# A change to a kernel

A Trainium2 kernel in Tile. Each change is traced through the code before it is run; then its result is given, and at the end why.

## The inputs

From the reference program:

~~~python
D_MODEL = 1024
BATCH = 1
SEQ = 1024
DEPTH = 2
RNN_WIDTH = 1024
RNN_BLOCKS = 16
RNN_CONV = 4
LRU_C = 8.0
NSA_HEADS = 16
NSA_KV_HEADS = 4
HEAD_DIM = 64
GQA_REP = NSA_HEADS // NSA_KV_HEADS
CMP_BLOCK = 32
CMP_STRIDE = 16
CMP_HIDDEN = 128
SLC_BLOCK = 64
SLC_TOPK = 4
WINDOW = 256
Q_CHUNK = 64
FORCE_BONUS = 1.0e4
ROPE_THETA = 500000.0
ROPE_DIM = HEAD_DIM // 4
SC_WIDTH = D_MODEL
SC_CONV = 3
D_FF = 2816
FFN_CONV = 3
EPS = 1e-6
NEG = -1e30
AB_SPLITS = (RNN_WIDTH, RNN_WIDTH, NSA_HEADS * HEAD_DIM) + (NSA_KV_HEADS * HEAD_DIM,) * 6 + (3 * NSA_HEADS,)
AB_IN = sum(AB_SPLITS)
AB_MIX = RNN_WIDTH + NSA_HEADS * HEAD_DIM
kernel_name = 'hybrid_rglru_nsa_shortconv_trunk'
~~~

The reference program's inputs, by name, type and shape:

~~~text
x: float32 [1, 1024, 1024]
c: float32 [1, 1024]
mod_w: float32 [2, 1024, 6144]
mod_b: float32 [2, 6144]
norm_mix_pre: float32 [2, 1024]
norm_mix_post: float32 [2, 1024]
norm_ffn_pre: float32 [2, 1024]
norm_ffn_post: float32 [2, 1024]
ab_w_in: float32 [1, 1024, 4656]
ab_conv_w: float32 [1, 4, 1024]
ab_conv_b: float32 [1, 1024]
lru_w_r: float32 [1, 16, 64, 64]
lru_b_r: float32 [1, 1024]
lru_w_i: float32 [1, 16, 64, 64]
lru_b_i: float32 [1, 1024]
lru_lam: float32 [1, 1024]
cmp_pe_k: float32 [1, 32, 64]
cmp_pe_v: float32 [1, 32, 64]
cmp_wk1: float32 [1, 2048, 128]
cmp_wk2: float32 [1, 128, 64]
cmp_wv1: float32 [1, 2048, 128]
cmp_wv2: float32 [1, 128, 64]
ab_w_out: float32 [1, 2048, 1024]
sc_w_in: float32 [1, 1024, 3072]
sc_conv_w: float32 [1, 3, 1024]
sc_conv_b: float32 [1, 1024]
sc_w_out: float32 [1, 1024, 1024]
ffn_w_gate: float32 [2, 1024, 2816]
ffn_w_up: float32 [2, 1024, 2816]
ffn_conv_w: float32 [2, 3, 2816]
ffn_conv_b: float32 [2, 2816]
ffn_w_down: float32 [2, 2816, 1024]
~~~

## The kernel

This version passes the check below. Parts that the changes do not touch are left out, as marked.

~~~python
import math
from contextlib import ExitStack
import itertools
import numpy as np
import concourse.bass as bass
import concourse.tile as tile
from concourse import mybir
from concourse._compat import with_exitstack
FT = mybir.dt.float32
FR = mybir.dt.float32r
BF = mybir.dt.bfloat16
AF = mybir.ActivationFunctionType
OP = mybir.AluOpType
# ... lines 14 to 17 left out
D = 1024
# ... lines 19 to 22 left out
FF = 2816
NF = FF // 128
# ... lines 25 to 28 left out
EPS = 1e-6
# ... lines 30 to 44 left out
def _unit_order():
# ... lines 46 to 48 left out
    for k in range(8):
        order += [("modk", k, h) for h in range(2)]
        order += [("ab", j) for j, after in zip((24, 25, 36), (1, 2, 3)) if after == k]
    later = mod(0, 2, 4, 3)
    ab = [("ab", 28), ("ab", 29), ("k1", 0), ("k1", 1)]
    ab += [("ab", j) for j in (26, 27, 32)] + [("v1", 0), ("v1", 1)]
    ab += [("ab", j) for j in (33, 16, 17, 18, 19, 20, 21, 22, 23, 34, 35)]
    ab += [("ab", 0), ("ab", 8)]
    for j in range(7):
        ab += [("ab", j + 1), ("lru", j), ("ab", 9 + j)]
    ab += [("lru", 7), ("ab", 30), ("ab", 31)]
    for n, u in enumerate(ab):
        order.append(u)
        if u[0] == "ab" and later and n > 0:
            order.append(later.pop(0))
# ... lines 64 to 66 left out
    def out(kind, n):
        for th in range(2):
            order.extend(kind + (dh, fp) for dh in range(2) for fp in range(n // 2))
    def ffn(i, mods):
        for f in range(NF):
            order.extend([("fg", i, f), ("fu", i, f)])
            for _ in range(2 if f % 8 == 7 else 1):
                if mods and f > 0:
                    order.append(mods.pop(0))
        order.extend(mods)
        out(("fd", i), NF)
    ffn(0, mod(0, 5) + mod(1, 1, 0))
    mods = mod(1, 2, 4, 3)
    for c in range(4):
        for us in ((8 + 2 * c, 16 + 2 * c), (9 + 2 * c, 17 + 2 * c), (2 * c, 2 * c + 1)):
            order.extend(("sc", u) for u in us)
            if c > 0 or us[0] > 8:
                order.extend(mods.pop(0) for _ in range(2))
# ... lines 85 to 89 left out
UNIT_AT = {u: i for i, u in enumerate(dict.fromkeys(UNITS))}
GATES = ("ab", 36)
# ... lines 92 to 96 left out
class K:
# ... lines 98 to 102 left out
    def pool(self, name, bufs=1, **kw):
        return self.tc.tile_pool(name=name, bufs=bufs, reuse_waits="tile", **kw)
# ... lines 105 to 107 left out
    def pool_sub(self, out, a, b):
        self.nc.gpsimd.tensor_tensor(out, a, b, op=OP.subtract)
# ... lines 110 to 127 left out
    def w_pump(self, ahead):
        upto = min(len(UNITS), self.w_next + ahead)
        while True:
            moved = False
            while self.w_dma_n < len(UNITS) and self.w_room():
# ... lines 133 to 142 left out
            while self.w_split_n < upto and self.w_split_n < self.w_dma_n:
# ... lines 144 to 153 left out
                st = self.w_st.pop(i)
                if UNITS[i] == GATES:
                    h3, s3 = (x.rearrange("p (k n) -> p k n", n=128) for x in (hi, st))
                    self.nc.scalar.copy(h3[:, :, :64], s3[:, :, :64])
                    self.pool_sub(h3[:, :, 64:], s3[:, :, :64], h3[:, :, :64].bitcast(FT))
# ... lines 159 to 163 left out
                self.nc.scalar.copy(hi, st)
                for c in (slice(0, 512), slice(512, 1024)):
                    self.pool_sub(lo[:, c], st[:, c], hi[:, c].bitcast(FT))
# ... lines 167 to 182 left out
    def w_free(self, i, pump=0):
        if _is_raw(UNITS[i]):
            self.w_done.add(i)
            self.w_st.pop(i)
        else:
            self.w_hl.pop(i)
# ... lines 189 to 191 left out
    def mod_unit(self, i, v, k):
# ... lines 193 to 200 left out
        if k == 7:
            macc = self.macc
            def columns():
                m = self.psbig().rearrange("p a (b n) -> p (a b) n", n=128)
# ... lines 205 to 209 left out
            self.mod_due.append(columns)
    def mods_here(self, limit=99):
        n = 0
        while n < limit and self.w_next < len(UNITS) and _is_mod(UNITS[self.w_next]):
            self.mod_unit(*UNITS[self.w_next][1:])
            n += 1
            if n % 8 == 5 and self.mod_due:
                self.mod_due.pop()()
        if self.mod_due:
            self.mod_due.pop()()
    def mod_col(self, gain, i, v):
        c = self.p_sm.tile([128, 8], FT, name="rowc", bufs=2)
        self.nc.vector.scalar_tensor_tensor(c, self.modc[:, i, v * 8:v * 8 + 8], 1.0, self.col(gain, 0, 8), op0=OP.add, op1=OP.mult)
        return c
    def row(self, out, gain, i, v):
        nc = self.nc
        c = self.mod_col(gain, i, v)
        for h in range(2):
            ps = self.ps1()
            for k in range(4):
                nc.tensor.transpose(ps[:, k * 128:(k + 1) * 128], c[:, 4 * h + k:4 * h + k + 1].to_broadcast([128, 128]), self.ident)
            nc.scalar.copy(out[:, h * 512:(h + 1) * 512], ps)
    def rstd(self, x, junk):
        nc = self.nc
        v = self.p_sm.tile([128, 1], FT, name="rs_v", bufs=8)
        nc.scalar.activation(junk, x, AF.Square, accum_out=v)
        nc.vector.tensor_scalar(v, v, 1.0 / D, EPS, op0=OP.mult, op1=OP.add)
        r = self.p_sm.tile([128, 1], FT, name="rs_r", bufs=8)
        nc.gpsimd.tensor_tensor(r, v, self.mhalf, op=OP.pow)
        return r
    def bnd1(self, tt, rowG, src, dst, x, last=False):
        nc = self.nc
        s = slice(tt * 128, (tt + 1) * 128)
        nc.sync.dma_start(x, src[s, :])
        y = self.y[tt]
        r = self.rstd(y, self.junk())
        nc.vector.tensor_tensor(y, y, rowG, op=OP.mult)
        nc.vector.scalar_tensor_tensor(x, y, r, x, op0=OP.mult, op1=OP.add)
        nc.sync.dma_start(dst[s, :], x)
        if not last:
            r = self.rstd(x, self.junk())
            nc.scalar.activation(y, x, AF.Copy, scale=r)
    def proj(self, w, ps, m=128, halves=(0, 1)):
        hi, lo = w
# ... lines 254 to 260 left out
    def split(self, hi, lo, x, eng="pool", act=True):
        if act:
            self.nc.scalar.copy(hi, x)
        else:
            self.nc.vector.tensor_copy(hi, x)
        if eng == "pool":
            self.pool_sub(lo, x, hi.bitcast(FT))
        else:
            self.nc.vector.tensor_tensor(lo, x, hi.bitcast(FT), op=OP.subtract)
    def y_tile(self, n, name="y"):
        return self.p_y.tile([128, 1024], FT, name=name, tag=f"y{n}")
    def run(self):
        nc, tc, ctx, aps = self.nc, self.tc, self.ctx, self.aps
        self.p_c = ctx.enter_context(tc.tile_pool(name="const", bufs=1))
        self.p_sm = ctx.enter_context(tc.tile_pool(name="small", bufs=2))
# ... lines 276 to 283 left out
        self.mhalf = self.p_c.tile([128, 1], FT, name="mhalf")
        nc.vector.memset(self.mhalf, -0.5)
# ... lines 286 to 288 left out
        self.d_x = [self.p_d.tile([T, D], FT, name=f"d_x{i}") for i in range(3)]
# ... lines 290 to 294 left out
        self.d_act = [self.p_d.tile([n, 128, T], FT, name=f"d_act{i}") for i, n in enumerate((NF, 8, NF))]
# ... lines 296 to 309 left out
    def mixer_ab_in(self, es, es_kv):
# ... lines 311 to 317 left out
        self.psbig = lambda: p_ps.tile([128, 2, 512], FT, name="mm")
        self.ps1 = lambda: p_ps.tile([128, 2, 512], FT, name="mm")[:, 0, :]
# ... lines 320 to 325 left out
        with self.pool("wkA0") as p:
            xs = []
            xt = p.tile([128, 8, T], FT, name="xt")
            self.new_macc = lambda v: self.p_sm.tile([128, D], FT, name="macc", bufs=1)
            self.p_w0, self.n0 = p, 2
            for tt in range(NT):
                xs.append(p.tile([128, D], FT, name="xs", bufs=8))
# ... lines 333 to 339 left out
            xps = [self.psbig() for _ in range(3)]
            mps = self.psbig()
# ... lines 342 to 344 left out
            opened, ks, mas, wait = {}, [], {}, []
            def x_tile(tt):
                x = xs[tt]
                r = self.rstd(x, h_lo[:, tt, :])
# ... lines 349 to 355 left out
                nc.scalar.copy(xt[:, :, tt * 128:(tt + 1) * 128], psf)
            def mod_k(k, h, ui, w):
# ... lines 358 to 379 left out
                wait.append(k)
            def h_k(k):
                sc, sh = A[:, k:k + 1], self.modc[:, 0, k:k + 1]
                hf = p.tile([128, D], FT, name="xs", bufs=8)
                nc.scalar.activation(h_hi[:, k, :], xt[:, k, :], AF.Identity, scale=sc, bias=sh)
                nc.scalar.activation(hf, xt[:, k, :], AF.Identity, scale=sc, bias=sh)
                for s in (slice(0, 512), slice(512, 1024)):
                    self.pool_sub(h_lo[:, k, s], hf[:, s], h_hi[:, k, s].bitcast(FT))
                ks.append(k)
                for want in opened:
                    part(want, k)
            def part(want, k):
# ... lines 392 to 396 left out
                for n, (st, mv, m) in enumerate(parts):
# ... lines 398 to 400 left out
            def next_unit():
# ... lines 402 to 405 left out
                else:
                    opened[u] = (ui, w, self.psbig())
                    for k in ks:
# ... lines 409 to 411 left out
            while UNITS[self.w_next][0] == "modk" or len(opened) < 3:
                while len(wait) > 1:
                    h_k(wait.pop(0))
                next_unit()
            while wait:
                h_k(wait.pop(0))
# ... lines 418 to 421 left out
        nc.scalar.activation(spt[:, 1], spt[:, 0], AF.Exp, scale=-1.0)
# ... lines 423 to 445 left out
        def later(n, f):
            due.append((self.tick + n, next(seq), f))
# ... lines 448 to 454 left out
        def unit(want, m=128):
            ui, w = self.w_get(want)
            ps = self.psbig()
# ... lines 458 to 460 left out
        def step():
# ... lines 462 to 480 left out
        def kc_unit(b, t):
            if t == 0:
                kcs[b] = []
                for e in range(2):
                    x = kcp.tile([128, NG, KCW], FR, name=f"kc{e}")
                    nc.vector.tensor_copy(x[:, :, T - 1:], z[:, None, :KCW - T + 1].to_broadcast([128, NG, KCW - T + 1]))
                    kcs[b].append(x)
            hi, lo = kcs[b]
            if b == 0:
                ui, _, ps = opened[("ab", 24 + t)]
                self.w_free(ui)
            else:
                ps = unit(("ab", 26 + t))
            for s in range(2):
                for o in range(2):
                    src = flat(ps)[64 * s:64 * s + 64, o:]
                    r = slice(64 * o, 64 * o + 64)
                    g = 2 * t + s
                    nc.scalar.copy(hi[r, g, :T - o], src)
                    nc.vector.tensor_tensor(lo[r, g, :T - o], src, hi[r, g, :T - o].bitcast(FT), op=OP.subtract)
            step()
        def compress(b):
            kc = kcs[b]
            us = [self.w_get(("k1" if b == 0 else "v1", i)) for i in range(2)]
            ps = self.psbig()
# ... lines 506 to 528 left out
            def second():
                ps = self.psbig()
                if b == 0:
                    hi, lo = w2["wk2"]
                    o = ps[:, 0, :256]
                    for n, (st, m) in enumerate(((hi, gh), (hi, gl_), (lo, gh))):
                        nc.tensor.matmul(o, st, m, start=(n == 0), stop=(n == 2))
                    o = o.rearrange("p (g n) -> p g n", g=NG)
                    for s in range(2):
                        r = slice(64 * s, 64 * s + 64)
                        nc.scalar.copy(bdk[0][r, :, r], o[r])
                        nc.vector.tensor_tensor(bdk[1][r, :, r], o[r], bdk[0][r, :, r].bitcast(FT), op=OP.subtract)
                else:
                    hi, lo = w2["wv2"]
                    for g in range(NG):
                        sl = slice(g * 64, g * 64 + 64)
                        for n, (st, m) in enumerate(((gh, hi), (gh, lo), (gl_, hi))):
                            nc.tensor.matmul(ps[:64, 0, sl], st[:, sl], m, start=(n == 0), stop=(n == 2))
                    o = ps[:64, 0, :256].rearrange("p (g n) -> p g n", g=NG)
                    for r in (slice(0, 64), slice(64, 128)):
                        nc.scalar.copy(vcmp[r, :, 0], o)
                        nc.vector.tensor_tensor(vcmp[r, :, 1], o, vcmp[r, :, 0].bitcast(FT), op=OP.subtract)
            return second
        def k_unit(b, t):
            ps = unit(("ab", (28 if b == 0 else 32) + t))
            hi, lo = big("t1", FR), big("t2", FR)
            nc.scalar.copy(hi, flat(ps))
            nc.vector.tensor_tensor(lo, flat(ps), hi.bitcast(FT), op=OP.subtract)
            for e, x in enumerate((hi, lo)):
                for s in range(2):
                    nc.sync.dma_start(self.d_k[b, 2 * t + s, e], x[64 * s:64 * s + 64].bitcast(FT))
            step()
# ... lines 561 to 563 left out
        ui, _, ps = opened[GATES]
        self.w_free(ui)
        gl, g2 = big("t4"), big("t6")
        nc.scalar.copy(g2[:64], flat(ps)[64:])
        nc.vector.tensor_tensor(gl[:64], flat(ps)[:64], g2[:64], op=OP.add)
        nc.scalar.activation(gl[:64], gl[:64], AF.Sigmoid)
        def gates_t():
            ps = self.psbig()
            for tt in range(NT):
                nc.tensor.transpose(ps[:, 0, tt * 64:(tt + 1) * 64], gl[:64, tt * 128:(tt + 1) * 128], self.ident[:64, :64])
            nc.scalar.copy(gates, ps[:, 0, :].rearrange("p (t c) -> p t c", c=64)[:, :, :48])
        later(3, gates_t)
        step()
# ... lines 577 to 591 left out
        def rope(rows, n):
            xs = []
            for x in range(2):
                a = rp.tile([128, T], FT, name=f"ra{x}")
                b = rp.tile([128, T], FT, name="ru")
                nc.sync.dma_start(a[:n], rows(x, 0))
                nc.sync.dma_start(b[:n], rows(x, 1))
                self.pool_add(a[:n], a[:n], b[:n])
                xs.append(a)
            c, s = cs[:n, 0], cs[:n, 1]
            for x in range(2):
# ... lines 603 to 606 left out
                nc.vector.tensor_tensor(t[:n], t[:n], u[:n], op=OP.subtract if x == 0 else OP.add)
# ... lines 608 to 610 left out
                nc.sync.dma_start(rows(x, 0), hi[:n].bitcast(FT))
                nc.sync.dma_start(rows(x, 1), lo[:n].bitcast(FT))
# ... lines 613 to 616 left out
        def q_cmp(j, qh, ql):
            g = j // 2
            ps = self.psbig()
# ... lines 620 to 625 left out
            nc.scalar.copy(sT, flat(ps))
            def trans():
                ps = self.psbig()
# ... lines 629 to 639 left out
                nc.vector.tensor_tensor(s3, s3, mx[:, :, None].to_broadcast([128, 16, NCMP]), op=OP.subtract)
# ... lines 641 to 656 left out
                dst = self.d_pg[g, :, :, 2 * (j % 2):2 * (j % 2) + 2, :].rearrange("t p s n -> p t (s n)")
                nc.sync.dma_start(dst, pg.rearrange("p (t n) -> p t n", t=NT))
# ... lines 659 to 685 left out
        for j in range(8):
            ps = unit(("ab", 16 + j))
            hi, lo = big("t1", FR), big("t2", FR)
            nc.scalar.activation(hi, flat(ps), AF.Copy, scale=0.125)
            nc.vector.scalar_tensor_tensor(lo, flat(ps), 0.125, hi.bitcast(FT), op0=OP.mult, op1=OP.subtract)
            for b, x in enumerate((hi, lo)):
# ... lines 692 to 694 left out
            step()
        def flush():
            while due:
# ... lines 698 to 700 left out
        def v_unit(b, t, vt, mk_vx):
            ps = unit(("ab", (30 if b == 0 else 34) + t))
            nc.scalar.copy(vt, flat(ps))
            def v_t():
                ps = self.psbig()
# ... lines 706 to 708 left out
                src = psf.rearrange("p t (g d) -> p g t d", g=2)
                for gg in range(2):
                    vx = mk_vx().rearrange("p (t e d) -> p t e d", t=NT, e=2)
                    nc.scalar.copy(vx[:, :, 0, :], src[:, gg])
                    nc.vector.tensor_tensor(vx[:, :, 1, :], src[:, gg], vx[:, :, 0, :].bitcast(FT), op=OP.subtract)
                    nc.sync.dma_start(self.d_v[b, 2 * t + gg], vx.rearrange("p t e d -> p (t e d)").bitcast(FT))
            later(2-b, v_t)
            step()
# ... lines 717 to 725 left out
        def conv(j):
            ps = unit(("ab", j))
# ... lines 728 to 730 left out
            nc.scalar.activation(xc, X, AF.Identity, scale=cw(3), bias=self.col("ab_cb", j))
# ... lines 732 to 735 left out
            step()
            return xc, xh, xl
        def gate(j):
            ps = unit(("ab", 8 + j))
            gg = big("t4")
            nc.scalar.activation(gg, flat(ps), AF.Gelu_apprx_tanh)
            step()
            return gg
        def rnn(j, xc, xh, xl, gg):
# ... lines 745 to 749 left out
            for e, bias in enumerate(("b_r", "b_i")):
                ps = self.psbig()
                w = slice(128 * e, 128 * e + 128)
                for n, (st, mv) in enumerate(((bh, xh), (bh, xl), (bl, xh))):
# ... lines 754 to 757 left out
                gt.append(t)
            r, i = gt
            th = big("t7")
            nc.scalar.activation(th, r, AF.Tanh, scale=sp8[:, 1, j:j + 1])
            a = r
            nc.scalar.activation(a, r, AF.Exp, scale=sp8[:, 0, j:j + 1])
            w = big("t8")
            nc.scalar.activation(w, a, AF.Square)
# ... lines 766 to 775 left out
        nxt = conv(0), gate(0)
        for j in range(7):
            (x, gg), x1 = nxt, conv(j + 1)
            rnn(j, *x, gg)
            nxt = x1, gate(j + 1)
        rnn(7, *nxt[0], nxt[1])
# ... lines 782 to 793 left out
    def load_k(self, g):
        ks = []
        for b in range(2):
# ... lines 797 to 799 left out
            ks.append(t.bitcast(FR))
        self.KV[g] = [ks, None]
    def load_v(self, g):
        vs = []
        for b in range(2):
            t = self.p_kv.tile([128, NT, 2, HD], FT, name=f"v{b}", bufs=1)
            self.nc.sync.dma_start(t.rearrange("p t e d -> p (t e d)"), self.d_v[b, g])
            vs.append(t.bitcast(FR))
# ... lines 808 to 816 left out
    def attention(self, es):
# ... lines 818 to 824 left out
        self.junk = lambda: p2.tile([128, D], BF, name="junk")
        mk_pb = lambda: p2.tile([128, 1024], FT, name="pb", bufs=4)
# ... lines 827 to 829 left out
        for f in (mk_pb, self.junk, mk_ol, mk_of, mk_oc):
            f()
        p2.tile([128, 512], FT, name="dummy", bufs=1)
        self.ps1 = lambda: p_dn.tile([128, 512], FT, name="dn")
# ... lines 834 to 837 left out
        def y_half(tt, h, ps):
# ... lines 839 to 841 left out
            else:
                nc.scalar.copy(y, ps)
                self.y_has.add((tt, h))
        def down_half(tt, h, ws, ah, al, s):
            ps = p_dn.tile([128, 512], FT, name="dn")
            n, last = 0, 3 * len(ws) - 1
            for f, (hi, lo) in enumerate(ws):
# ... lines 849 to 858 left out
        def filler(c, ws):
            tts = [qt for _, qt in self.order[8 * c:8 * c + 8]]
            rn_load(c, tts[0])
            for n, tt in enumerate(tts):
                if n < 7:
                    rn_load(c, tts[n + 1])
                t = rn.pop((c, tt))
                for h in range(2):
                    yield lambda h=h, t=t, tt=tt: down_half(tt, h, ws, t[:, :, 0, :], t[:, :, 1, :], slice(0, 128))
        def score_steps(st):
# ... lines 869 to 874 left out
            ks = KV[g][0]
# ... lines 876 to 878 left out
            for hp in range(2):
                mx = p.tile([128, 2, 4], FT, name="mx", bufs=3)
                sm = p.tile([128, 2, 2], FT, name="sm", bufs=3)
                for hh in range(2):
                    h = 2 * hp + hh
                    P = mk_pb() if qt >= 4 else p.tile([128, 512], FT, name="ps", bufs=4)
                    W = p.tile([128, 384], FT, name="pw", bufs=8)
                    st["P"].append(P)
                    st["W"].append(W)
                    def scores(h=h, hh=hh, P=P, W=W, mx=mx, sm=sm):
                        prev = -3e38
                        for c0 in range(0, nk, 512):
                            n = min(512, nk - c0)
                            ps = p_s.tile([128, 512], FT, name="s")
                            for e in range(2):
                                nc.tensor.matmul(ps[:, :n], q[:, h, :], ks[0][:, e, c0:c0 + n], start=(e == 0), stop=(e == 1))
                            acc = mx[:, hh, c0 // 512:c0 // 512 + 1]
                            nc.vector.tensor_tensor_reduce(out=P[:, c0:c0 + n], in0=ps[:, :n], in1=bt[:, c0:c0 + n], scale=1.0,
                                                           scalar=prev, op0=OP.add, op1=OP.max, accum_out=acc)
                            prev = acc
                        ps = p_s.tile([128, 512], FT, name="s")
                        for e in range(2):
                            nc.tensor.matmul(ps[:, :nw], q[:, h, :], ks[1][:, e, w0:nk], start=(e == 0), stop=(e == 1))
                        accw = mx[:, hh, 2:3]
                        nc.vector.tensor_tensor_reduce(out=W[:, :nw], in0=ps[:, :nw], in1=win[:, 384 - nw:], scale=1.0,
                                                       scalar=-3e38, op0=OP.add, op1=OP.max, accum_out=accw)
# ... lines 905 to 907 left out
                        nc.scalar.activation(P[:, :nk], P[:, :nk], AF.Exp, bias=mx[:, hh, li:li + 1], accum_out=sm[:, hh, 0:1])
                        nc.scalar.activation(W[:, :nw], W[:, :nw], AF.Exp, bias=accw, accum_out=sm[:, hh, 1:2])
                    yield scores
                def norm(hp=hp, sm=sm):
                    nc.vector.reciprocal(sm, sm)
                    nc.vector.tensor_tensor(sm, sm, gates[:, qt, 4 * g + 2 * hp:4 * g + 2 * hp + 2, 1:3], op=OP.mult)
                    for hh in range(2):
                        P, W = st["P"][2 * hp + hh], st["W"][2 * hp + hh]
# ... lines 916 to 918 left out
        def pv_steps(st):
# ... lines 920 to 923 left out
            tiles = {}
            O = p_o.tile([128, 4, 128], FT, name="o")
            last = len(items) - 1
            def tr(n):
# ... lines 928 to 930 left out
                for h in range(4):
                    if kind == "c":
                        src = pg[:, h, :]
                    elif kind == "s":
                        src = st["P"][h][:, k * 128:(k + 1) * 128]
                    else:
                        src = st["W"][h][:, k * 128 - w0:k * 128 - w0 + 128]
                    nc.tensor.transpose(ps[:m, h, :], src, self.ident)
                hi = p2.tile([128, 4, 128], FR, name="pth", bufs=3)
                nc.scalar.copy(hi[:m], ps[:m])
                if kind == "c":
                    nc.vector.tensor_tensor(hi[m:], ps[:m], hi[:m].bitcast(FT), op=OP.subtract)
                    tiles[n] = (hi, None)
                else:
                    lo = p2.tile([128, 4, 128], FR, name="ptl", bufs=3)
                    nc.vector.tensor_tensor(lo, ps, hi.bitcast(FT), op=OP.subtract)
                    tiles[n] = (hi, lo)
            def pv(n):
                kind, k = items[n]
                hi, lo = tiles.pop(n)
# ... lines 951 to 954 left out
                if lo is not None:
# ... lines 956 to 965 left out
            nc.scalar.copy(ol, O[64:])
# ... lines 967 to 970 left out
            nc.scalar.copy(oc[:, 0], of)
            nc.vector.tensor_tensor(oc[:, 1], of, oc[:, 0].bitcast(FT), op=OP.subtract)
# ... lines 973 to 983 left out
        for _ in score_steps_run(score_steps(cur)):
            pass
        for n, (g, qt) in enumerate(units):
# ... lines 987 to 991 left out
            nxt = None
            sc = iter(())
            if n + 1 < len(units):
                if units[n + 1][0] != g:
                    load_k(g + 1)
                nxt = unit_load(*units[n + 1])
                sc = score_steps(nxt)
# ... lines 999 to 1005 left out
            for _ in pvs:
                k += 1
                while done_s < ns and done_s * npv <= k * ns:
# ... lines 1009 to 1012 left out
                while done_f < nf and (done_f + 1) * npv <= (k + 1) * nf:
# ... lines 1014 to 1021 left out
            for h in range(2):
                down_half(qt, h, ws, oc[:, 0], oc[:, 1], slice(0, 128))
            if g == NG - 1:
                if n % 8 == 0:
                    rowG = self.p_sm.tile([128, D], FT, name="macc", bufs=1)
                    self.row(rowG, "mix_post0", 0, 2)
                    bx = self.p_kv.tile([128, 2, T], FT, name="k0", bufs=2)
                if nxt:
                    self.bnd1(qt, rowG, aps["x"], self.d_x[0], bx[:, n % 2, :])
                else:
                    self.last = (qt, rowG)
            cur = nxt
        for x in wsr[NG - 1] + wsa[NG - 1]:
            self.w_free(x[0])
    def rest(self, es):
# ... lines 1037 to 1041 left out
        self.psbig = lambda: p_ps.tile([128, 2, 512], FT, name="mm")
        self.ps1 = lambda: p_ps.tile([128, 512], FT, name="one", bufs=6)
        self.junk = lambda: p_j.tile([128, D], BF, name="junk")
        half = lambda h: slice(512 * h, 512 * h + 512)
# ... lines 1046 to 1048 left out
        def wsplit(src):
            hi, lo = p_x.tile([128, 512], FR, name="xh", bufs=10), p_x.tile([128, 512], FR, name="xl", bufs=10)
            nc.scalar.copy(hi, src)
            self.pool_sub(lo, src, hi.bitcast(FT))
            return hi, lo
        def pair_jobs(u1, u2, plain):
            self.mods_here()
            i1, s1 = self.w_get(u1)
            a11, a12 = s1[:, half(0)], s1[:, half(1)]
# ... lines 1058 to 1061 left out
            a21, a22 = s2[:, half(0)], s2[:, half(1)]
# ... lines 1063 to 1073 left out
            S1, S2, S3, S4 = S12[:, half(0)], S12[:, half(1)], S34[:, half(0)], S34[:, half(1)]
# ... lines 1075 to 1078 left out
            tt(S2, S1, a11, op=OP.subtract)
            yield
            wt[u1, "S2"] = wsplit(S2)
            tt(S3, a11, a21, op=OP.subtract)
            yield
            wt[u1, "S1"] = wsplit(S1)
            tt(S4, a12, S2, op=OP.subtract)
# ... lines 1086 to 1094 left out
        def out_jobs(u, th):
            self.mods_here()
            i, s = self.w_get(u)
            fp = u[-1]
            wt[u, 2 * fp] = wsplit(s[:, half(0)])
            yield
            wt[u, 2 * fp + 1] = wsplit(s[:, half(1)])
            self.w_free(i, 2)
            yield
        def phases():
            fg = lambda i: [(("fg", i, f), ("fu", i, f)) for f in range(NF)]
            sc = [p for c in range(4) for p in ((8 + 2 * c, 16 + 2 * c), (9 + 2 * c, 17 + 2 * c), (2 * c, 2 * c + 1))]
            out = lambda kind, n: [kind + (dh, fp) for _ in range(2) for dh in range(2) for fp in range(n // 2)]
            return [fg(0), out(("fd", 0), NF), [(("sc", a), ("sc", b)) for a, b in sc], out(("sco",), 8), fg(1), out(("fd", 1), NF)]
        def all_jobs():
            for n, us in enumerate(phases()):
                for m, u in enumerate(us):
                    for _ in (out_jobs(u, 0) if n % 2 else pair_jobs(*u, m < 2)):
# ... lines 1113 to 1115 left out
        def jobs_upto(n):
            while done[0] < n and next(jobs, None) is not None:
                done[0] += 1
        def job_count(n):
            return sum(2 * len(us) if m % 2 else 7 * len(us) - 6 for m, us in enumerate(phases()[:n]))
        BLK = {"B11": (0, 1), "B21": (2, 3), "B22": (4, 5), "T1": (6, 7), "T2": (8, 9), "T3": (11, 12), "T4": (13, 10)}
        hb = {}
        def new_blocks(names):
            for b in names:
                hb[b] = [slot(n, b).rearrange("p a (b n) -> p (a b) n", n=512) for n in BLK[b]]
        def temp(n, name):
            return slot(n, name, FT).rearrange("p a (b n) -> p (a b) n", n=512)
        def bsplit(b, k, x, dve=False):
            hi, lo = hb[b][0][:, k, :], hb[b][1][:, k, :]
            nc.scalar.copy(hi, x)
            if dve:
                nc.vector.tensor_tensor(lo, x, hi.bitcast(FT), op=OP.subtract)
            else:
                self.pool_sub(lo, x, hi.bitcast(FT))
        def trans(ps, th, k):
            for q in range(4):
                nc.tensor.transpose(ps[:, q * 128:(q + 1) * 128], self.y[4 * th + q][:, k * 128:(k + 1) * 128], self.ident)
        def affine(out, ps, AB, k):
            nc.vector.tensor_scalar(out, ps, AB[0][:, k:k + 1], AB[1][:, k:k + 1], op0=OP.mult, op1=OP.add)
        h1 = []
        def keep_first():
            h1[:] = [temp(12, "h11"), temp(13, "h21")]
        def h_first(th, AB, keep, ks=range(8)):
            for k in ks:
                if k % 4 == 0:
                    new_blocks(("B11", "B21")[k // 4:k // 4 + 1])
                    if keep and k == 0:
                        keep_first()
                ps = self.ps1()
                trans(ps, th, k)
                hf = h1[k // 4][:, k % 4, :] if keep else p_x.tile([128, 512], FT, name="hf", tag="xl" if k % 2 else "xh", bufs=10)
                affine(hf, ps, AB, k)
                bsplit(("B11", "B21")[k // 4], k % 4, hf, k % 2 == 0)
        def h_again(k):
            if k == 0:
                keep_first()
            hi, lo = (x[:, k % 4, :].bitcast(FT) for x in hb[("B11", "B21")[k // 4]])
            nc.vector.tensor_tensor(h1[k // 4][:, k % 4, :], hi, lo, op=OP.add)
        class Second:
            def __init__(s, th, AB):
                s.th, s.AB = th, AB
                new_blocks(("B22", "T1"))
                s.x12, s.x22, s.t1, s.b21, s.t4 = temp(10, "h12"), temp(11, "h22"), *h1, []
# ... lines 1164 to 1170 stand in the diff
                affine(x22, pb, s.AB, k + 4)
                bsplit("B22", k, x22)
                nc.scalar.activation(x12, pa, AF.Identity, scale=s.AB[0][:, k:k + 1], bias=s.AB[1][:, k:k + 1])
                s.sub(t1, x12, t1)
                bsplit("T1", k, t1, k % 2 == 1)
            def two(s, k):
                x12, x22, t1, b21 = (x[:, k, :] for x in (s.x12, s.x22, s.t1, s.b21))
                if k == 0:
                    new_blocks(("T2",))
                s.sub(x12, x22, x12)
                s.sub(x22, x22, t1)
                bsplit("T2", k, x22)
                s.t4.append(p_x.tile([128, 512], FT, name="t4", tag="xl" if k % 2 else "xh", bufs=10))
                s.sub(s.t4[k], b21, x22)
            def three(s, n):
                if n % 2 == 0:
                    new_blocks(("T4" if n else "T3",))
                for k in (2 * (n % 2), 2 * (n % 2) + 1):
                    if n < 2:
                        bsplit("T3", k, s.x12[:, k, :])
                    else:
                        bsplit("T4", k, s.t4[k])
        class Pair:
            def __init__(s, u, n, ts, post):
                s.u, s.n, s.ts, s.post = u, n, ts, post
                s.steps = iter((s.p1, s.e1, s.p2, s.e2, s.p6, s.e6, s.p5, s.e5, s.p7, s.e7, s.p3, s.e3, s.p4, lambda: None))
                s.left = 7
            def step(s):
                next(s.steps)()
                next(s.steps)()
                s.left -= 1
            def tiles(s, nU):
                s.G, U = self.y_tile(4 + s.n % 2, "G"), self.y_tile(6 + s.n % 2, "U")
# ... lines 1204 to 1225 stand in the diff
            def prod(s, ps, w, b, start, again=False):
                wh, wl = (x.rearrange("p (k n) -> p k n", n=128) for x in (wt.get if again else wt.pop)((s.u[0], w)))
                bh, bl = hb[b]
                n = 0
                for k in range(4):
                    for st, mv in ((wh, bh), (wh, bl), (wl, bh)):
                        nc.tensor.matmul(ps, st[:, k, :], mv[:, k, :], start=start and n == 0, stop=n == 11, skip_group_check=True)
                        n += 1
            def p1(s):
                s.a = self.ps1()
                s.prod(s.a, "A11", "B11", True)
            def e1(s):
                s.U, = s.tiles(1)
                nc.scalar.copy(s.G1, s.a)
            def p2(s):
                s.c = self.ps1()
                s.prod(s.c, "A12", "B21", True)
            def e2(s):
                nc.vector.tensor_tensor(s.G1, s.c, s.G1, op=OP.add)
            def p6(s):
                s.prod(s.a, "S2", "T2", False)
            def e6(s):
                nc.scalar.copy(s.G2, s.a)
            def p5(s):
                s.c = self.ps1()
                s.prod(s.c, "S1", "T1", True)
                s.post.g1(s)
            def e5(s):
                nc.scalar.copy(s.U, s.c)
            def p7(s):
                s.prod(s.a, "S3", "T3", False)
            def e7(s):
                nc.vector.tensor_tensor(s.U, s.a, s.U, op=OP.add)
            def p3(s):
                s.prod(s.c, "S4", "B22", False)
            def e3(s):
                nc.vector.tensor_tensor(s.G2, s.c, s.G2, op=OP.add)
            def p4(s):
                s.prod(s.a, "A22", "T4", False)
                s.post.g2(s)
        def up_phase(ph, ts, post, AB, extra):
            us = phases()[ph]
            base = job_count(ph)
            end = job_count(ph + 1)
            ps = [Pair(u, n, ts, post) for n, u in enumerate(us)]
            p0, p1 = ps[:2]
            jobs_upto(base + 4)
            for n in range(4):
# ... lines 1274 to 1287 stand in the diff
                jobs_upto(base + 9 + n)
            p0.sec_end()
            for n in range(4):
                p1.sec(n)
                h.three(n)
                jobs_upto(base + 13 + n)
            p1.sec_end()
            at = base + 8
            for n, p in enumerate(ps):
                if n < 2:
                    continue
                while p.left:
                    jobs_upto(min(at + 10, end + 8))
                    p.step()
                    at += 1
                    if n == len(ps) - 1:
                        extra(7 - p.left)
                post.end(p)
        acts = {}
        def act_load(d, n, th, fp):
            at = fp if th == 0 else 4 + (fp + 7) % 10 if n == NF else 4 + fp
            if at < 14 and fp < 10 or th == 0:
                t = slot(at, "act")
                hi, lo = t[:, 0, :], t[:, 1, :]
            else:
                hi, lo = (self.p_y.tile([128, 1024], FR, name="act", tag=f"y{6 + e}") for e in range(2))
# ... lines 1314 to 1320 stand in the diff
            r = half(h)
            nc.scalar.activation(acc[:, r], G[:, r], AF.Identity, scale=cw(2), bias=cb)
            for s in (1, 2):
                a, b = max(r.start, s), r.stop
                nc.vector.scalar_tensor_tensor(acc[:, a:b], G[:, a - s:b - s], cw(2 - s), acc[:, a:b], op0=OP.mult, op1=OP.add)
        class PostFfn:
            def __init__(s, i, d):
                s.i, s.d = i, d
            def conv(s, p, h):
                if not hasattr(p, "acc"):
                    p.acc = self.y_tile(p.n % 2, "acc")
                conv(p.acc, p.G, h, lambda k: self.col(f"ffn_cw{s.i}", k * NF + p.n), self.col(f"ffn_cb{s.i}", p.n))
            def g1(s, p):
                if p.ts[0] == 0:
                    s.conv(p, 0)
            def g2(s, p):
                if p.ts[0]:
                    s.conv(p, 0)
                s.conv(p, 1)
            def end(s, p):
                for h, u in ((p.ts[1], p.U), (p.ts[0], p.a)):
                    x = p.acc[:, half(h)]
                    nc.scalar.activation(x, x, AF.Silu)
                    nc.vector.tensor_tensor(x, x, u, op=OP.mult)
                nc.sync.dma_start(s.d[p.n], p.acc)
        class PostSc:
            def __init__(s, d):
                s.d, s.accs = d, {}
            def g1(s, p):
                pass
            def g2(s, p):
                pass
            def end(s, p):
                c, e = divmod(p.n, 3)
                tt = nc.vector.tensor_tensor
                if e < 2:
                    j = 2 * c + e
                    tt(p.G2, p.G2, p.U, op=OP.mult)
                    tt(p.G1, p.G1, p.a, op=OP.mult)
                    acc = s.accs[j] = self.y_tile(e, "acc")
                    for h in range(2):
                        conv(acc, p.G, h, lambda k: self.col("sc_cw", k * 8 + j), self.col("sc_cb", j))
                    return
                a, b = s.accs.pop(2 * c), s.accs.pop(2 * c + 1)
                b1, b2 = (b[:, half(h)] for h in p.ts)
                tt(b2, b2, p.U, op=OP.mult)
                tt(b1, b1, p.a, op=OP.mult)
                for h in range(2):
                    tt(a[:, half(h)], a[:, half(h)], p.G[:, half(h)], op=OP.mult)
                nc.sync.dma_start(s.d[2 * c], a)
                nc.sync.dma_start(s.d[2 * c + 1], b)
        def out_phase(ph, d, n, norm, src, dst, nxt):
            us = phases()[ph]
            base = job_count(ph)
            end = job_count(ph + 1)
            loads = iter([(th, fp) for th in range(2) for fp in range(n // 2)])
            at = 0
            def load_upto(th, fp):
                while (th, fp) not in loaded:
                    x = next(loads)
                    if x not in loaded:
                        act_load(d, n, *x)
                        loaded.add(x)
            self.mods_here()
            rowG = self.p_sm.tile([128, D], FT, name="macc", bufs=1)
# ... lines 1386 to 1404 stand in the diff
                    tail = 4 if (th, dh) == (1, 1) else 0
                    ws = {}
                    for f in range(n):
                        for a in range(6):
                            if (th, f + a) < (1, n):
                                x = (th, (f + a) // 2) if f + a < n else (th + 1, (f + a - n) // 2)
                                if x[0] < 2 and (dh == 1 or x[0] == th):
                                    load_upto(*x)
                        jobs_upto(min(base + at + 8, end + (4 if nxt else 0)))
                        u = us[at // 2]
                        ws[f] = wt.pop((u, f))
                        at += 1
                        if f < n - tail:
# ... lines 1418 to 1430 stand in the diff
                        keep(ps, th, dh, q)
# ... lines 1432 to 1440 stand in the diff
        def mods_of(i, gain, v_sc, v_sh):
            return self.mod_col(gain, i, v_sc), self.modc[:, i, v_sh * 8:v_sh * 8 + 8]
# ... lines 1443 to 1449 stand in the diff
        AB = mods_of(0, "ffn_pre0", 4, 3)
        h_first(1, AB, True, range(2))
        self.bnd1(*self.last, aps["x"], self.d_x[0], slot(6, "x", FT)[:, 0, :])
        jobs_upto(4)
        h_first(1, AB, True, range(2, 8))
        up_phase(0, (1, 0), PostFfn(0, self.d_act[0]), AB, acts_ahead(self.d_act[0], NF))
        AB = out_phase(1, self.d_act[0], NF, ("ffn_post0", 0, 5), self.d_x[0], self.d_x[1], (1, "mix_pre1", 1, 0))
        up_phase(2, (0, 1), PostSc(self.d_act[1]), AB, acts_ahead(self.d_act[1], 8))
        AB = out_phase(3, self.d_act[1], 8, ("mix_post1", 1, 2), self.d_x[1], self.d_x[2], (1, "ffn_pre1", 4, 3))
        up_phase(4, (0, 1), PostFfn(1, self.d_act[2]), AB, acts_ahead(self.d_act[2], NF))
        out_phase(5, self.d_act[2], NF, ("ffn_post1", 1, 5), self.d_x[2], aps["out"], None)
def score_steps_run(it):
    for f in it:
        f()
        yield
@with_exitstack
def trunk_kernel(ctx, tc, aps, stop_after=None, dbg=None):
    K(ctx, tc, aps, stop_after, dbg).run()
def _cols_of(v):
    v = np.asarray(v, np.float32)
    return v.reshape(-1, 128).T
def host_arrays(inp):
    f = lambda k: np.asarray(inp[k], np.float32)
    cols = np.zeros((128, NCOL), np.float32)
    def put(name, a):
        o, n = COL[name]
        cols[:, o:o + n] = a
    put("c", _cols_of(f("c")[0]))
    for i in range(2):
        put(f"mod_b{i}", _cols_of(f("mod_b")[i]))
        for a, b in (("mix_pre", "norm_mix_pre"), ("mix_post", "norm_mix_post"),
                     ("ffn_pre", "norm_ffn_pre"), ("ffn_post", "norm_ffn_post")):
            put(f"{a}{i}", _cols_of(f(b)[i]))
        put(f"ffn_cw{i}", np.concatenate([_cols_of(f("ffn_conv_w")[i, k]) for k in range(3)], 1))
        put(f"ffn_cb{i}", _cols_of(f("ffn_conv_b")[i]))
    put("ab_cw", np.concatenate([_cols_of(f("ab_conv_w")[0, k]) for k in range(4)], 1))
    put("ab_cb", _cols_of(f("ab_conv_b")[0]))
    put("b_r", _cols_of(f("lru_b_r")[0]))
    put("b_i", _cols_of(f("lru_b_i")[0]))
    put("lam", _cols_of(f("lru_lam")[0]))
    put("pe_k", _cols_of(f("cmp_pe_k")[0]))
    put("pe_v", _cols_of(f("cmp_pe_v")[0]))
    put("sc_cw", np.concatenate([_cols_of(f("sc_conv_w")[0, k]) for k in range(3)], 1))
    put("sc_cb", _cols_of(f("sc_conv_b")[0]))
# ... lines 1494 to 1512 left out
    for s in range(2):
        r = slice(64 * s, 64 * s + 64)
        lru[:, r, 64 * s:64 * s + 64] = wr[s::2]
        lru[:, r, 128 + 64 * s:192 + 64 * s] = wi[s::2]
    ab = f("ab_w_in")[0]
    ab = np.concatenate([ab, np.zeros((D, 4736 - ab.shape[1]), np.float32)], 1)
    srcs = {"ab": ab, "sc": f("sc_w_in")[0]}
    rows = f("ab_w_out")[0]
# ... lines 1521 to 1524 left out
    for u, i in UNIT_AT.items():
# ... lines 1526 to 1530 left out
        elif u[0] == "abo":
            wu[i] = rows[u[1] * 128:(u[1] + 1) * 128]
        elif u[0] in ("fd", "sco"):
            w = fd[u[1]] if u[0] == "fd" else f("sc_w_out")[0]
            dh, fp = u[-2:]
            w = w[fp * 256:(fp + 1) * 256, dh * 512:(dh + 1) * 512]
# ... lines 1537 to 1547 left out
def kernel(**inputs):
# ... lines 1549 to 1556 left out
    aps["out"] = nc.dram_tensor("out_0_dram", (T, D), FT, kind="ExternalOutput").ap()
# ... lines 1558 to 1560 left out
    return r.results[0]["out_0_dram"].reshape(1, T, D)
~~~

## The check

Each version is built for the chip and then run in the instruction-level simulator with its race detector on. The run must end, and the outputs must be finite and agree with the reference within bounds. A version can fail by a data race, a semaphore race, a deadlock, NaN or inf, wrong values, a read of memory that it has not written, or a refusal by the build. The simulator fills memory that was never written with NaN and refuses most reads of bytes that still belong to an earlier tile. Tile gives a tile its slot at its first write; tiles of one tag take their slots in the order in which the code first writes them, while other ready work may be reordered; a deadlock over slots is found when the kernel is built. The race detector takes semaphore waits and drains, with what follows from them, as order. Queue order serves between TensorE's matmuls and transposes, except in the row-tile case below; on another engine it does not order a compute instruction's write after an earlier compute instruction's read, whatever the distance. It also counts as data races, when nothing orders them, two engines on one PSUM bank and 32-partition quadrant, reads included; two matmuls from different row tiles of one tiling mode into one bank and quadrant; and two Pool instructions in which different Q7 cores both read or both write the same 16 partitions, the cores being counted from each operand's start partition. A wait on an engine's compute instruction covers its earlier compute instructions. Most reads of SBUF or PSUM bytes last written under another tensor's name are refused, padding included.

## Change 1, to the kernel above

~~~diff
--- before.py
+++ after.py
@@ -1164,7 +1164,8 @@
             def sub(s, o, a, b):
                 nc.vector.tensor_tensor(o, a, b, op=OP.subtract)
             def one(s, k):
-                pa, pb = self.ps1(), self.ps1()
+                ps = self.psbig()
+                pa, pb = ps[:, 0, :], ps[:, 1, :]
                 trans(pb, s.th, k + 4)
                 trans(pa, s.th, k)
                 x12, x22, t1 = s.x12[:, k, :], s.x22[:, k, :], s.t1[:, k, :]
@@ -1204,22 +1205,23 @@
                 s.G1, s.G2 = (s.G[:, half(h)] for h in s.ts)
                 return [U[:, half(h)] for h in range(nU)]
             def pre(s, n):
-                if n == 0:
-                    s.U1, s.U2 = s.tiles(2)
-                    s.a, s.b = self.ps1(), self.ps1()
                 w, b = (("A11", "B11"), ("A21", "B11"), ("A12", "B21"), ("A22", "B21"))[n]
-                ps, o = ((s.a, s.G2), (s.b, s.U2), (s.a, s.G1), (s.b, s.U1))[n]
-                s.prod(ps, w, b, n < 2, True)
-                nc.scalar.copy(o, ps)
+                ps = self.ps1()
+                s.prod(ps, w, b, True, True)
+                if n < 2:
+                    s.ab = getattr(s, "ab", []) + [ps]
+                    return
+                if n == 2:
+                    s.U1, = s.tiles(1)
+                o = (s.G1, s.U1)[n - 2]
+                nc.scalar.copy(o, s.ab[n - 2])
+                nc.vector.tensor_tensor(o, ps, o, op=OP.add)
             def sec(s, n):
-                if n == 0:
-                    s.a, s.b = self.ps1(), self.ps1()
                 w, b = (("A12", "B22"), ("A22", "B22"), ("A11", "T1"), ("A21", "T1"))[n]
-                s.prod((s.a, s.b)[n % 2], w, b, n < 2)
+                s.prod(s.ab[n % 2], w, b, False)
             def sec_end(s):
-                nc.vector.tensor_tensor(s.G2, s.a, s.G2, op=OP.add)
-                nc.vector.tensor_tensor(s.U2, s.b, s.U2, op=OP.add)
-                s.a, s.U = s.U1, s.U2
+                nc.scalar.copy(s.G2, s.ab[0])
+                s.a, s.U = s.U1, s.ab[1]
                 s.post.g1(s)
                 s.post.g2(s)
                 s.post.end(s)
@@ -1274,14 +1276,9 @@
                 p0.pre(n)
                 jobs_upto(base + 5 + n)
             h = Second(ts[1], AB)
-            p1.pre(0)
-            h.one(0)
-            p1.pre(1)
-            h.one(1)
-            h.one(2)
-            p1.pre(2)
-            h.one(3)
-            p1.pre(3)
+            for n in range(4):
+                h.one(n)
+                p1.pre(n)
             for n in range(4):
                 p0.sec(n)
                 h.two(n)
@@ -1314,7 +1311,10 @@
             v = lambda x: x.rearrange("p (f t) -> p f t", f=2)
             nc.sync.dma_start(v(lo.bitcast(FT)), d[2 * fp:2 * fp + 2, :, half(th)].rearrange("f p t -> p f t"))
             nc.scalar.copy(hi, lo.bitcast(FT))
-            self.pool_sub(lo, lo.bitcast(FT), hi.bitcast(FT))
+            if th == 0 and fp > 3:
+                nc.vector.tensor_tensor(lo, lo.bitcast(FT), hi.bitcast(FT), op=OP.subtract)
+            else:
+                self.pool_sub(lo, lo.bitcast(FT), hi.bitcast(FT))
             for e in range(2):
                 acts[th, 2 * fp + e] = (v(hi)[:, e, :], v(lo)[:, e, :])
         def conv(acc, G, h, cw, cb):
@@ -1386,19 +1386,34 @@
             self.row(rowG, *norm)
             AB = mods_of(*nxt) if nxt else None
             self.y = [None] * NT
-            between = []
+            between = {}
             def mm(ps, th, dh, f, q, w):
                 for k, (st, mv) in enumerate(((0, 0), (0, 1), (1, 0))):
                     nc.tensor.matmul(ps[q], acts[th, f][st][:, q * 128:(q + 1) * 128], w[mv],
                                      start=f == 0 and k == 0, stop=f == n - 1 and k == 2, skip_group_check=True)
+            ss = {}
             def keep(ps, th, dh, q):
                 tt = 4 * th + q
                 if dh == 0:
                     self.y[tt] = self.y_tile(q)
-                nc.scalar.copy(self.y[tt][:, half(dh)], ps[q])
+                    ss[tt] = self.p_sm.tile([128, 2], FT, name="rs_v", bufs=8)
+                nc.scalar.activation(self.junk()[:, :512], ps[q], AF.Square, accum_out=ss[tt][:, dh:dh + 1])
+                nc.vector.tensor_tensor(self.y[tt][:, half(dh)], ps[q], rowG[:, half(dh)], op=OP.mult)
+                if dh == 0:
+                    nc.vector.tensor_scalar(ss[tt][:, 0:1], ss[tt][:, 0:1], 1.0 / D, EPS, op0=OP.mult, op1=OP.add)
             def norms(tt):
                 x = self.y_tile(4 + tt % 2, "x") if tt < 4 else slot(9 + 2 * (tt % 2), "x", FT)[:, 0, :]
-                self.bnd1(tt, rowG, src, dst, x, nxt is None)
+                rows = slice(tt * 128, (tt + 1) * 128)
+                nc.sync.dma_start(x, src[rows, :])
+                v, y = ss.pop(tt), self.y[tt]
+                nc.vector.scalar_tensor_tensor(v[:, 0:1], v[:, 1:2], 1.0 / D, v[:, 0:1], op0=OP.mult, op1=OP.add)
+                r = self.p_sm.tile([128, 1], FT, name="rs_r", bufs=8)
+                nc.gpsimd.tensor_tensor(r, v[:, 0:1], self.mhalf, op=OP.pow)
+                nc.vector.scalar_tensor_tensor(x, y, r, x, op0=OP.mult, op1=OP.add)
+                nc.sync.dma_start(dst[rows, :], x)
+                if nxt:
+                    r = self.rstd(x, self.junk())
+                    nc.scalar.activation(y, x, AF.Copy, scale=r)
             for th in range(2):
                 for dh in range(2):
                     ps = [self.ps1() for _ in range(4)]
@@ -1418,13 +1433,11 @@
                             for q in range(4):
                                 mm(ps, th, dh, f, q, ws[f])
                             ws.pop(f)
-                        for _ in range(1 if n == NF else 2):
-                            if between and th == 1:
-                                between.pop(0)()
+                        if th == 1:
+                            for g in between.pop(f, ()):
+                                g()
                         if nxt and n == NF and (th, dh) == (1, 1) and 8 <= f < 16:
                             h_again(f - 8)
-                    while between:
-                        between.pop(0)()
                     for q in range(4):
                         for f in sorted(ws):
                             mm(ps, th, dh, f, q, ws[f])
@@ -1432,9 +1445,12 @@
                         if dh == 1 and th == 1:
                             norms(4 + q)
                     if (th, dh) == (0, 1):
-                        between += [lambda: None] + [lambda tt=tt: norms(tt) for tt in range(4)]
+                        at_norm, at_h = ((1, 2, 3, 4), range(7, 15)) if n == NF else ((0, 0, 1, 1), (3, 3, 4, 4, 5, 5, 6, 6))
+                        for i, f in enumerate(at_norm):
+                            between.setdefault(f, []).append(lambda i=i: norms(i))
                         if nxt:
-                            between += [lambda k=k: h_first(0, AB, n < NF, ks=(k,)) for k in range(8)]
+                            for k, f in enumerate(at_h):
+                                between.setdefault(f, []).append(lambda k=k: h_first(0, AB, n < NF, ks=(k,)))
             acts.clear()
             loaded.clear()
             return AB
@@ -1443,7 +1459,7 @@
         loaded = set()
         def acts_ahead(d, n):
             def extra(step):
-                for fp in {2: (0, 1), 4: (2,)}.get(step, ()):
+                for fp in {1: (0, 1), 2: (2, 3)}.get(step, ()):
                     act_load(d, n, 0, fp)
                     loaded.add((0, fp))
             return extra
~~~

### Trace

1. Hunks in order.
   - `Second.one`: `pa, pb` become the halves of one `psbig()` tile (tag "mm", two banks).
   - `Pair.pre/sec/sec_end`: `s.ab` keeps two "one" banks open from `pre` to `sec`. U2 is dropped, and `s.U` becomes the PSUM tile `ab[1]`.
   - `up_phase`: `h.one(n)` now comes before `p1.pre(n)`.
   - `act_load`: for `th == 0 and fp > 3` the low part is subtracted on VectorE.
   - `out_phase`: `between` becomes a dict keyed by f. `keep` squares and scales straight from PSUM, `ss` tiles use tag "rs_v", and `norms` is written out.
   - `acts_ahead`: `{2: (0, 1), 4: (2,)}` becomes `{1: (0, 1), 2: (2, 3)}`.

2. `one`: do two engines collide on one bank? `affine(x22, pb, ...)` is VectorE on bank 1 of the tile, and `nc.scalar.activation(x12, pa, ...)` is ScalarE on bank 0. Each half is 512 fp32, exactly 2 KiB, so the readers are in different banks. The tile is finished within each `one(k)`, so the next trip only waits. Closed.

3. Do the "one" slots run out? The tag has `bufs=6`.
   - p0 holds two (`ab[0]`, `ab[1]`), and its `pre(2)` and `pre(3)` tiles are read and done.
   - p1 holds two more, and its `pre(2)` and `pre(3)` tiles need at most two. The peak is 6.
   - `h.one` no longer draws from this tag.
   - Slots come from a free pool, so the held banks do not block tiles first written after them. `sec` allocates nothing, and `sec_end` lets p0's banks go. No cycle appears.

4. `pre`/`sec` values.
   - `ab[0]` = A11·B11 with start True. At n=2 it is copied to G1, and `ps` = A12·B21 is added, giving G1 = A11·B11 + A12·B21.
   - `sec` then adds A12·B22 and A11·T1 with start False. The former G2 was the same three products.
   - `ab[1]` likewise gives A21·B11 + A22·B22 + A21·T1, and U1 gives A21·B11 + A22·B21.
   - The Trainium skill (PSUM page) says a matmul without `first_mm` adds where the bit is set, and that a synchronised read in mid-group is allowed. Nothing else starts in those banks.
   - `again` keeps A11 and A21 in `wt` until `sec` pops them. Values agree.

5. `s.U` in PSUM: is it legal in `post.end`? `tensor_tensor(x, x, u)` and `tt(p.G2, p.G2, p.U)` have one PSUM input each, on VectorE. Legal.

6. `act_load` on VectorE: `lo` in place from two SBUF inputs, same partitions, fp32 view into FR. It has the same operands as the Pool form. Legal.

7. `keep`: `activation(... ps[q], AF.Square ...)` and `tensor_tensor(..., ps[q], rowG ...)` read one bank from ScalarE and VectorE, with no data link between them. Are they ordered? It is one tile, and the framework serializes any same-bank pair of two engines within a tensor. Closed.

8. `ss` arithmetic: column 0 becomes s0/D + EPS, and `norms` adds s1/D before the power −0.5. `y` already carries rowG, so x + y·r equals the former result. "rs_v" has 8 buffers: four held after (0,0), and `rstd` in `norms` takes a fifth. `ss.pop` comes after both halves have been written. Closed.

9. `between`:
   - For n = 22, norms run at f = 1..4 and h at f = 7..14, all within (1,0).
   - For n = 8, norms run at f = 0, 0, 1, 1 and h at f = 3..6, all below 8.
   - Nothing is left when `keep` at the end of (1,0) opens new y0..y3 tiles.
   - `h_again` at (1,1) f = 8..15 follows `h_first`. Closed.

10. `acts_ahead`, slot side: in the last pair `extra(7 - p.left)` gives `extra(1)` after p1 (the last B11 read) and `extra(2)` after p2 (the last B21 read). `act_load` for th 0 uses `at = fp`, so fp 0, 1 take slots 0, 1 (B11) and fp 2, 3 take slots 2, 3 (B21). The blocks are free by then in program order. The SBUF side holds.

11. `acts_ahead`, DRAM side: who writes `d[2 * fp:2 * fp + 2]` before the load? The new fp = 3 reads d[6:8].
   - PostFfn, n = 22: `nc.sync.dma_start(s.d[p.n], p.acc)` for pairs 6 and 7 comes long before pair 21. That is sound for phases 0 and 4.
   - PostSc, phase 2, has 12 pairs. `c, e = divmod(p.n, 3)`, and the stores occur only at e = 2: `nc.sync.dma_start(s.d[2 * c], a)` and the one for `2 * c + 1`. Pair 2 stores d[0], d[1]; pair 5 d[2], d[3]; pair 8 d[4], d[5]; pair 11 d[6], d[7].
   - Pair 11 is the last pair, `len(ps) - 1`.

12. Order within pair 11: `while p.left:` runs `p.step()` and then `extra(7 - p.left)`. `post.end(p)` stands after the loop. After the second step `extra(2)` calls `act_load(d, 8, 0, 2)` and `act_load(d, 8, 0, 3)`. The latter issues `dma_start(v(lo...), d[6:8, :, half(0)]...)` while the stores of d[6] and d[7] are still to be traced. Dependencies follow traced order, so the later store waits for this read as a write after read; the load does not wait for the store.

13. Is the load repeated later? `loaded.add((0, 3))` follows, and `load_upto` skips it: `if x not in loaded`. So `acts[0, 6]` and `acts[0, 7]` keep these bytes, and phase 3 multiplies them for tokens 0..511. The previous table stopped at fp = 2, that is d[4:6], written by pair 8.

14. What do the bytes hold? `d_act[1]` is its own [8, 128, T] DRAM tile, distinct from `d_act[0]` and `d_act[2]`, and its only printed writers are the PostSc stores. Planes 6 and 7 have never been written when the DMA reads them. The tile was already first written at pair 2, and the build need not refuse.

15. Weighing: slots, banks, arithmetic and engine legality hold. The certain fault, on every schedule, is the prefetch of fp = 3 in the short-convolution phase, which reads `d_act[1][6:8]` before the last pair stores it. Dependency tracking orders the pair the wrong way round, so no race is expected. The simulator should meet a read of never-written DRAM. The same bytes are NaN-filled, so a NaN report is the nearest alternative naming.

Verdict before the run: it reads memory that it has not written, or goes out of bounds (chance of passing: 3 in 100).

### Result

The version produced NaN or inf.

~~~text
NonfiniteError: d_act1_84 has 131072 nan elements, 100%
~~~

## Trying a fix

Steps 11 to 13 found it: the 131072 elements of `d_act1_84` are 2 planes × 128 × 512 tokens, all of `d[6:8, :, half(0)]`. The repair must leave (0, 3) to `load_upto` when `n` is 8, since only pair 11's `post.end` stores those planes.

~~~diff
--- before.py
+++ after.py
@@ -1460,5 +1460,5 @@
         def acts_ahead(d, n):
             def extra(step):
-                for fp in {1: (0, 1), 2: (2, 3)}.get(step, ()):
+                for fp in {1: (0, 1), 2: (2, 3) if n == NF else (2,)}.get(step, ()):
                     act_load(d, n, 0, fp)
                     loaded.add((0, fp))
~~~

With `n` = 8 the early loads end at d[4:6], which pair 8 stored. `load_upto` issues (0, 3) in phase 3, after pair 11's stores, so it waits for them. Both calls with NF keep the full prefetch. No tile or byte is added, and slot 3 is free by then. The remaining risk is a fault that the NaN hid, in the rewritten `keep` and `norms` or in the six "one" slots; the counts traced for both hold. Chance of passing: 88 in 100.

The patched version passed the check.

The pass confirms that the short-convolution phase no longer loads planes 6 and 7 ahead of their stores; the patched version was not run on a chip. The patch cures the fault and adds no order beyond the one the data needs. It drops only the early (0, 3) load inside pair 11 when `n` is 8, which the data never allowed. The other hunks passed together with it, and no run tested one alone.

## Why change 1 failed

The deciding rule is that dependencies follow the order in which the code issues accesses: a load issued before the store of its bytes takes the old bytes, and the store waits for it. The rule comes from Tile's tracking; the NaN report bears it out. Before the change, the fp 2 limit of the table protected these lines. A chip would be harmed: the same order feeds old HBM contents to the product for tokens 0 to 511 (not run).

The trace in hindsight. Steps 11 to 13 decided the case. Step 15 expected "The simulator should meet a read of never-written DRAM" as the first report; the run gave the NaN report that the same step named as the nearest alternative. The pass of the patched version agrees with steps 3, 4 and 9 on the "one" slots, the products in each `ab` and the f positions of `between`.

Step 14's remark that the build need not refuse held: the NaN report bears out that the program was built and run.

To carry over. When a prefetch of a DRAM buffer is moved earlier or widened, check for each phase sharing that helper which iteration stores each plane, and that this store is issued before the load; a last iteration that stores after its inner loop is the place to look.
